# A change to a kernel

A Trainium2 kernel in Tile. Each change is traced through the code before it is run; then its result is given, and at the end why.

## The inputs

From the reference program:

~~~python
D_MODEL = 1024
BATCH = 1
SEQ = 1024
DEPTH = 1
D_MIX = 2 * D_MODEL
ATTN_WIDTH = D_MIX // 2
SB_HEAD_DIM = 64
SB_HEADS = ATTN_WIDTH // SB_HEAD_DIM
SB_BLOCK = 128
SSD_WIDTH = D_MIX - ATTN_WIDTH
SSD_HEAD_DIM = 64
SSD_HEADS = SSD_WIDTH // SSD_HEAD_DIM
SSD_GROUPS = 2
SSD_STATE = 128
SSD_CONV_K = 4
SSD_CHUNK = 128
SSD_CONV_CH = SSD_WIDTH + 2 * SSD_GROUPS * SSD_STATE
IN_SPLITS = (ATTN_WIDTH, ATTN_WIDTH, ATTN_WIDTH, SSD_WIDTH, SSD_WIDTH,
             SSD_GROUPS * SSD_STATE, SSD_GROUPS * SSD_STATE, SSD_HEADS)
D_IN = sum(IN_SPLITS)
MEM_LEN = 256
XA_HEADS = 4
XA_HEAD_DIM = D_MODEL // XA_HEADS
D_FF = 2816
EPS = 1e-6
kernel_name = "hybrid_sb_ssd_macaron_layer"
_drawn_inputs = setup_inputs
def setup_inputs(seed: int = 0) -> dict:
    key = jax.random.key(seed)
    ks = iter(jax.random.split(key, 40))
    def w(shape, fan_in):
        return jax.random.normal(next(ks), (DEPTH,) + shape, jnp.float32) * fan_in ** -0.5
    def gain(n):
        return 1.0 + 0.02 * jax.random.normal(next(ks), (DEPTH, n), jnp.float32)
    x = jax.random.normal(next(ks), (BATCH, SEQ, D_MODEL), jnp.float32)
    mem = jax.random.normal(next(ks), (BATCH, MEM_LEN, D_MODEL), jnp.float32)
    dt0 = jnp.exp(jax.random.uniform(next(ks), (DEPTH, SSD_HEADS), jnp.float32,
                                     math.log(1e-3), math.log(1e-1)))
    dt_bias = dt0 + jnp.log(-jnp.expm1(-dt0))
    a_log = jnp.log(jax.random.uniform(next(ks), (DEPTH, SSD_HEADS), jnp.float32, 1.0, 16.0))
    return {
        "x": x, "mem": mem,
        "ffn1_pre_g": gain(D_MODEL),
        "ffn1_w_gu": w((D_MODEL, 2 * D_FF), D_MODEL),
        "ffn1_w_down": w((D_FF, D_MODEL), D_FF),
        "ffn1_post_g": gain(D_MODEL),
        "mix_pre_g": gain(D_MODEL),
        "w_in": w((D_MODEL, D_IN), D_MODEL),
        "conv_w": w((SSD_CONV_K, SSD_CONV_CH), SSD_CONV_K),
        "conv_b": 0.02 * jax.random.normal(next(ks), (DEPTH, SSD_CONV_CH), jnp.float32),
        "dt_bias": dt_bias,
        "a_log": a_log,
        "d_skip": 1.0 + 0.1 * jax.random.normal(next(ks), (DEPTH, SSD_HEADS), jnp.float32),
        "ssd_norm_g": gain(SSD_WIDTH),
        "attn_norm_g": gain(ATTN_WIDTH),
        "w_out": w((D_MIX, D_MODEL), D_MIX),
        "mix_post_g": gain(D_MODEL),
        "xa_pre_g": gain(D_MODEL),
        "mem_g": gain(D_MODEL),
        "xa_wq": w((D_MODEL, D_MODEL), D_MODEL),
        "xa_wkv": w((D_MODEL, 2 * D_MODEL), D_MODEL),
        "xa_wo": w((D_MODEL, D_MODEL), D_MODEL),
        "xa_post_g": gain(D_MODEL),
        "ffn2_pre_g": gain(D_MODEL),
        "ffn2_w_gu": w((D_MODEL, 2 * D_FF), D_MODEL),
        "ffn2_w_down": w((D_FF, D_MODEL), D_FF),
        "ffn2_post_g": gain(D_MODEL),
    }
def setup_inputs(seed=0):
    import zlib
    import numpy as np
    out = dict(_drawn_inputs(seed))
    spreads = {}
    factors = {'ffn1_pre_g': 3.666,
     'ffn1_post_g': 5.249,
     'mix_pre_g': 3.197,
     'conv_b': 3.94,
     'ssd_norm_g': 5.686,
     'attn_norm_g': 5.826,
     'mix_post_g': 4.117,
     'xa_pre_g': 4.922,
     'mem_g': 3.336,
     'xa_post_g': 17.598,
     'ffn2_pre_g': 30.755,
     'ffn2_post_g': 45.034,
     'd_skip': 8.0}
    for name, (base, spread) in spreads.items():
        noise = np.random.default_rng([zlib.crc32(name.encode()), seed]).standard_normal(out[name].shape)
        drawn = base * np.exp(spread * noise) if base else spread * noise
        out[name] = __import__('jax').numpy.asarray(drawn.astype(out[name].dtype))
    for name, factor in factors.items():
        out[name] = (out[name] * factor).astype(out[name].dtype)
    return out
~~~

## The kernel

This version passes the check below. Parts that the changes do not touch are left out, as marked.

~~~python
from contextlib import ExitStack, contextmanager
import numpy as np
import concourse.bacc as bacc
import concourse.bass as bass
import concourse.tile as tile
from concourse import mybir
from concourse.bass_utils import run_bass_kernel_spmd
F32 = mybir.dt.float32
F32R = mybir.dt.float32r
BF16 = mybir.dt.bfloat16
AF = mybir.ActivationFunctionType
ALU = mybir.AluOpType
AX = mybir.AxisListType
PSUM = bass.MemoryType.PSUM
P = 128
S = 1024
H = 512
KT = 8
D_MODEL = 1024
NFF = 22
MEM = 256
EPS = 1e-6
BIG = 131072.0
PARAMS = [
# ... lines 25 to 29 left out
PCOL = {}
# ... lines 31 to 34 left out
NPAR = _c
NOSYNC = mybir.DependencyInfo(mybir.DependencyClass.NoSync, mybir.DependencyReason.DATA)
class Kern:
    def __init__(self, nc, tc, ap):
        self.nc, self.tc, self.ap = nc, tc, ap
        self.uid = 0
        self.clock = 0.0
        self.prev = None
        self.floating = None
        self.pins = []
        self.later = []
        self.inlater = False
    def nm(self, base):
        self.uid += 1
        return f"{base}_{self.uid}"
    def t(self, pool, shape, dt, tag, bufs=None):
        kw = {} if bufs is None else {"bufs": bufs}
        return pool.tile(shape, dt, tag=tag, name=self.nm(tag), **kw)
    @contextmanager
    def pools(self, tag, left, right):
        with ExitStack() as st:
            def pool(n, **kw):
                return st.enter_context(
                    self.tc.tile_pool(name=self.nm(tag + n), bufs=1, reuse_waits="tile", **kw)
                )
            yield [pool(n) for n in left] + [pool(n, side="right") for n in right] + [pool("ps", space=PSUM)]
    def par(self, name, i=0, n=1):
        c, _ = PCOL[name]
        return self.params[:, c + i : c + i + n]
    def _after(self, ins, prev):
        self.tc.add_manual_dep(ins, prev.name, NOSYNC, reason="order on TensorE")
# ... lines 66 to 81 left out
    def kp(self, inst):
        if self.inlater:
            self.tc.keep_in_program_order(inst)
    def run_later(self, upto):
        self.inlater = True
        self.later.sort(key=lambda x: x[0])
        while self.later and self.later[0][0] <= upto:
            self.later.pop(0)[1]()
        self.inlater = False
    def mm(self, out, lhsT, rhs, start, stop):
        n = 1
        for d in out.shape[1:]:
            n *= d
        dt = rhs.dtype
        cost = n * 0.422 * (4 if dt == F32 else 1)
        if dt == F32R and n < 256:
            cost = 213.0
        self._pe(self.nc.tensor.matmul(out, lhsT, rhs, start=start, stop=stop), cost)
    def tr(self, out, src, ident=None):
        self._pe(self.nc.tensor.transpose(out, src, self.ident if ident is None else ident), 109.0)
    @contextmanager
    def pinned(self, at):
        self.floating = []
        yield
        if self.floating:
            self.pins.append((at, self.floating[0]))
        self.floating = None
    @staticmethod
    def run_all(gen):
        for _ in gen:
            pass
    def merge(self, a, ta, b, tb):
        ca = cb = 0.0
        live = [True, True]
        while live[0] or live[1]:
            i = 0 if live[0] and (not live[1] or ca * tb <= cb * ta) else 1
            t0 = self.clock
            try:
                next((a, b)[i])
            except StopIteration:
                live[i] = False
            d = self.clock - t0
            if i == 0:
                ca += d
            else:
                cb += d
    def wtile(self, src, gain):
        nc = self.nc
        raw = self.t(self.wp, [P, KT, P], F32, "wraw", bufs=2)
        nc.sync.dma_start(out=raw, in_=src)
        if gain is not None:
            nc.gpsimd.tensor_tensor(
                out=raw, in0=raw, in1=gain.unsqueeze(2).to_broadcast([P, KT, P]), op=ALU.mult
            )
        hi = self.t(self.wp, [P, KT, P], F32R, "whi", bufs=3)
        lo = self.t(self.wp, [P, KT, P], F32R, "wlo", bufs=3)
        self.split(hi, lo, raw)
        return hi, lo
    def wstream(self, srcs, ahead=1):
        q = []
        srcs = list(srcs)
        while srcs or q:
            while srcs and len(q) <= ahead:
                q.append(self.wtile(*srcs.pop(0)))
            yield q.pop(0)
    def split(self, hi, lo, src, eng=None):
        self.kp(self.nc.scalar.copy(hi, src))
        self.kp(
            (eng or self.nc.vector).tensor_tensor(out=lo, in0=src, in1=hi.bitcast(F32), op=ALU.subtract)
        )
    def mm3(self, ps, pairs, first=True, last=True):
        n = len(pairs)
        for i, (wh, wl, xh, xl) in enumerate(pairs):
            self.mm(ps, wh, xh, first and i == 0, False)
            self.mm(ps, wh, xl, False, False)
            self.mm(ps, wl, xh, False, last and i == n - 1)
    def proj(self, w, hh):
        wh, wl = w
        ps = self.t(self.mmp, [P, H], F32, "mm")
        for k in range(KT):
            self.mm3(
                ps, [(wh[:, k, :], wl[:, k, :], self.XH[hh][k], self.XL[hh][k])], k == 0, k == KT - 1
            )
            yield
        return ps
    def kvproj(self, w, mh, ml):
        wh, wl = w
        ps = self.t(self.mmp, [P, H], F32, "mm")[:, 0:MEM]
        for k in range(KT):
            self.mm3(
                ps, [(wh[:, k, :], wl[:, k, :], mh[k // 4][:, k % 4, :], ml[k // 4][:, k % 4, :])],
                k == 0, k == KT - 1,
            )
            if k % 2 == 1:
                yield
        return ps
    def proj_now(self, w, hh):
        g = self.proj(w, hh)
        while True:
            try:
                next(g)
            except StopIteration as e:
                return e.value
    def rms_cols(self, groups, c, ones=None, r2=None):
        nc = self.nc
        ps = self.t(self.msp, [P, H], F32, "ms", bufs=1)
        nb = 0
        for accs in groups:
            for b in range(accs[0].shape[1] // P):
                for i, acc in enumerate(accs):
                    self.mm(
                        ps[:, nb : nb + 1], acc[:, b * P : (b + 1) * P],
                        (self.ones if ones is None else ones)[: acc.shape[0], 0:1], i == 0, i == len(accs) - 1,
                    )
                nb += 1
        if r2 is not None:
            self.kp(nc.vector.tensor_tensor(out=c, in0=ps[:, 0:nb], in1=r2, op=ALU.mult))
            self.kp(nc.vector.tensor_tensor(out=c, in0=c, in1=r2, op=ALU.mult))
            self.kp(nc.scalar.activation(c, c, AF.Sqrt, bias=self.eps))
        else:
            self.kp(nc.scalar.activation(c, ps[:, 0:nb], AF.Sqrt, bias=self.eps))
        self.kp(nc.vector.reciprocal(c, c))
        if r2 is not None:
            self.kp(nc.vector.tensor_tensor(out=c, in0=c, in1=r2, op=ALU.mult))
    def rms_rows(self, c, r):
        nc = self.nc
        pool, tag = self.msp, "ms"
        nb = c.shape[1]
        dg = self.t(self.tp, [P, 4, P], F32, "dg", bufs=1)
        self.kp(
            nc.vector.tensor_tensor(
                out=dg[:, 0:nb, :], in0=self.ident[:, :].unsqueeze(1).to_broadcast([P, nb, P]),
                in1=c.unsqueeze(2).to_broadcast([P, nb, P]), op=ALU.mult,
            )
        )
        ps = self.t(pool, [P, H], F32, tag, bufs=1)
        self.mm(ps[:, 0 : nb * P], self.one, dg[:, 0:nb, :].rearrange("p a b -> p (a b)"), True, True)
        self.kp(nc.scalar.copy(r, ps[:, 0 : nb * P]))
    def sumsq(self, accs, i, src):
        nc = self.nc
        if i < 2:
            self.kp(nc.scalar.square(accs[i], src))
        else:
            sq = self.t(self.tp, [P, H], F32, f"sq{i % 2}")[:, 0 : src.shape[-1]]
            self.kp(nc.scalar.square(sq, src))
            eng = nc.gpsimd if i % 2 else nc.vector
            self.kp(eng.tensor_tensor(out=accs[i % 2], in0=accs[i % 2], in1=sq, op=ALU.add))
    def new_accs(self, n=H):
        return [self.t(self.fp, [P, H], F32, f"acc{i}")[:, 0:n] for i in range(2)]
    def xl(self, hh, dt):
        return self.t(self.xp, [P, H], dt, f"xl{hh}", bufs=KT + 1)
    def resid(self, hh, step, start=0):
        def one(d):
            XH, XL = self.XH[hh][d].bitcast(F32), self.XL[hh][d].bitcast(F32)
            self.XL[hh][d] = self.xl(hh, F32)
            self.kp(self.nc.gpsimd.tensor_tensor(out=self.XL[hh][d], in0=XH, in1=XL, op=ALU.add))
        self.later += [(self.clock + start + step * d, lambda d=d: one(d)) for d in range(KT)]
    def post(self, hh, gname, r2, out=None, step=None, cs=slice(0, H)):
        nc = self.nc
        n = cs.stop - cs.start
        nb = n // P
        accs = self.new_accs(n)
        for d in range(KT):
            self.sumsq(accs, d, self.F[hh][d][:, cs])
        c = self.t(self.tp, [P, 4], F32, "cpost", bufs=2)[:, 0:nb]
        r = self.t(self.fp, [P, H], F32, "rpost", bufs=1)[:, 0:n]
        def cols():
            self.rms_cols([accs], c, r2=None if r2 is None else r2[:, cs.start // P : cs.stop // P])
        def rows():
            self.rms_rows(c, r)
        def apply(d):
            F = self.F[hh][d][:, cs]
# ... lines 254 to 257 left out
            )
            self.kp(nc.vector.tensor_tensor(out=F, in0=F, in1=self.XL[hh][d][:, cs], op=ALU.add))
            if out is not None:
                nc.sync.dma_start(out=out[d, :, hh * H + cs.start : hh * H + cs.stop], in_=F)
                return
            self.XL[hh][d] = self.xl(hh, F32R)
            self.split(self.XH[hh][d], self.XL[hh][d], F, nc.gpsimd if d % 2 == 0 else nc.vector)
        accs2 = []
        def presum(d):
            if d == 0:
                accs2.extend(self.new_accs())
            self.sumsq(accs2, d, self.F[hh][d])
        T0 = self.clock
        if step is None:
            with self.pinned(T0 + 2500):
                cols()
            with self.pinned(T0 + 6000):
                rows()
            for d in range(KT):
                apply(d)
            if out is None:
                for d in range(KT):
                    presum(d)
                self.pre(hh, accs2, T0 + 23000, T0 + 28000)
            return
        t1, t2, t3 = (6000, 11000, 14000) if step > 2500 else (4500, 9000, 11000)
        q = [(t1, cols), (t2, rows)]
        for d in range(KT):
            t = t3 + step * d
            q.append((t, lambda d=d: apply(d)))
            if out is None:
                q.append((t + 800, lambda d=d: presum(d)))
        if out is None:
            c2 = self.t(self.rp, [P, 4], F32, f"cpre{hh}", bufs=2)
            r2_ = self.t(self.rp, [P, H], F32, f"rpre{hh}", bufs=1)
            q.append((t + t1 + 4000, lambda: self.rms_cols([accs2], c2)))
            q.append((t + t2 + 4000, lambda: self.rms_rows(c2[:, :], r2_)))
            self.next_norm = (r2_, c2)
        self.later += [(T0 + t, f) for t, f in q]
    def flush(self, hh):
        self.run_later(float("inf"))
        self.R[hh], self.C[hh] = self.next_norm
    def pre(self, hh, accs, t1, t2):
        c = self.t(self.rp, [P, 4], F32, f"cpre{hh}", bufs=2)
        r = self.t(self.rp, [P, H], F32, f"rpre{hh}", bufs=1)
        with self.pinned(t1):
            self.rms_cols([accs], c)
        with self.pinned(t2):
            self.rms_rows(c[:, :], r)
        self.R[hh], self.C[hh] = r, c
    def rows_of(self, c, tag, pool, bufs=1):
        r = self.t(pool, [P, c.shape[1] * P], F32, tag, bufs=bufs)
        self.rms_rows(c, r)
        return r
    def dtile(self, src):
        raw = self.t(self.dp, [P, 2, 256], F32, "draw", bufs=2)
        self.nc.sync.dma_start(out=raw, in_=src)
        wh = self.t(self.dp, [P, 2, 256], F32R, "dhi", bufs=self.db)
        wl = self.t(self.dp, [P, 2, 256], F32R, "dlo", bufs=self.db)
        self.split(wh, wl, raw)
        return wh, wl
    def down(self, blocks, halves, first, cs=slice(0, H)):
        nc = self.nc
        n = cs.stop - cs.start
        for q in range(4):
            ws = [self.dtile(src[q]) for src, _ in blocks]
            out = [
                (2 * q + dd, hh, slice(dd * P, (dd + 1) * P), self.t(self.dnp, [P, H], F32, "dn", bufs=4)[:, 0:n])
                for dd in range(2) for hh in halves
            ]
            ks = [(i, k) for i in range(len(blocks)) for k in range(2)]
            for j, (i, k) in enumerate(ks):
                for d, hh, c, ps in out:
                    xh, xl = blocks[i][1][(k, hh)]
                    self.mm3(
                        ps, [(ws[i][0][:, k, c], ws[i][1][:, k, c], xh[:, cs], xl[:, cs])], j == 0, j == len(ks) - 1
                    )
                    if j < len(ks) - 1:
                        continue
                    F = self.F[hh][d][:, cs]
                    if first:
                        nc.vector.tensor_copy(F, ps)
                    else:
                        nc.vector.tensor_tensor(out=F, in0=F, in1=ps, op=ALU.add)
    def new_F(self):
        self.F = [[self.t(self.fp, [P, H], F32, f"F{hh}{d}") for d in range(KT)] for hh in range(2)]
    def ffn(self, wgu, wdn, gpre, gpost, out=None, begin=None):
        nc = self.nc
        with self.pools("ff", ["a"], ["f"]) as (sp, fp, dnp):
# ... lines 347 to 349 left out
            NB = NFF // 2
            def gate(ps, hh):
                t = self.t(sp, [P, H], F32, "ft", bufs=2)
                nc.vector.tensor_tensor(out=t, in0=ps, in1=self.R[hh], op=ALU.mult)
                nc.scalar.activation(t, t, AF.Silu)
                return t
            def up(t, ps):
                nc.vector.tensor_tensor(out=t, in0=t, in1=ps, op=ALU.mult)
                hi = self.t(sp, [P, H], F32R, "hhi", bufs=7)
                lo = self.t(sp, [P, H], F32R, "hlo", bufs=7)
                self.split(hi, lo, t, nc.gpsimd)
                return hi, lo
            def one(f, hh, act):
                t = gate(self.proj_now(next(W), hh), hh)
                act[(f, hh)] = up(t, self.proj_now(next(W), hh))
            def both(f, act):
                w = next(W)
                ts = [gate(self.proj_now(w, hh), hh) for hh in range(2)]
                w = next(W)
                for hh in range(2):
                    act[(f, hh)] = up(ts[hh], self.proj_now(w, hh))
            idx = list(range(4 * NB))
            if begin is None:
                idx = [0, 1, 2, 3, 4, 5] + [0, 1, 2, 3, 4, 5] + idx[6:]
            idx += idx[-4:]
            W = [(wgu[i], g) for i in idx]
            act = {}
            if begin is None:
                W = self.wstream(W)
# ... lines 379 to 384 left out
            else:
# ... lines 386 to 395 left out
                W = self.wstream(W[3:])
# ... lines 397 to 430 left out
    def ssd(self):
        nc, ap = self.nc, self.ap
        g = self.par("mix_pre_g", 0, 8)
        with self.pools("ss", ["a"], ["b"]) as (ep, sp, pp):
            def evac(ps, u, hh):
                nc.vector.tensor_tensor(out=u[:, hh * H : (hh + 1) * H], in0=ps, in1=self.R[hh], op=ALU.mult)
            def conv(u, ti, out):
                nc.scalar.activation(
                    out, u, AF.Identity, scale=self.par("conv_w", 4 * ti + 3), bias=self.par("conv_b", ti)
                )
                for k in range(3):
                    o = out[:, 3 - k : S]
                    nc.vector.scalar_tensor_tensor(
                        out=o, in0=u[:, 0 : S - 3 + k], scalar=self.par("conv_w", 4 * ti + k), in1=o,
                        op0=ALU.mult, op1=ALU.add,
                    )
            def silu(tiles):
                for x in tiles:
                    nc.scalar.activation(x, x, AF.Silu)
            def conv_tile(w, ti, tag, bufs):
                u = self.t(ep, [P, S], F32, "u", bufs=2)
                for hh in range(2):
                    evac((yield from self.proj(w, hh)), u, hh)
                out = self.t(sp, [P, S], F32, tag, bufs=bufs)
                conv(u, ti, out)
                return out
            def z_tile(w):
                out = self.t(ep, [P, S], F32, "zs", bufs=3)
                for hh in range(2):
                    evac((yield from self.proj(w, hh)), out, hh)
                return out
            def dt_weights():
                raw = self.t(ep, [P, KT, 16], F32, "dtraw")
                nc.sync.dma_start(out=raw, in_=ap["w_dt"])
                nc.gpsimd.tensor_tensor(
                    out=raw, in0=raw, in1=g.unsqueeze(2).to_broadcast([P, KT, 16]), op=ALU.mult
                )
                w2 = self.t(ep, [P, KT, 32], F32R, "dtw")
                self.split(w2[:, :, 0:16], w2[:, :, 16:32], raw)
                return w2
            def dt_half(w2, dtT, hh):
                ps = self.t(self.mmp, [32, H], F32, "mm")
                for k in range(KT):
                    self.mm(ps, w2[:, k, :], self.XH[hh][k], k == 0, False)
                    self.mm(ps, w2[:, k, :], self.XL[hh][k], False, k == KT - 1)
                nc.vector.tensor_tensor(
                    out=dtT[:, hh * H : (hh + 1) * H], in0=ps, in1=self.R[hh][0:32, :], op=ALU.mult
                )
# ... lines 479 to 540 left out
            def bc(Bt, Ct):
                cbm = self.t(sp, [P, 8, P], F32, "cbm")
                Bl = self.t(sp, [P, 8, P], F32, "Bl")
                for c in range(8):
                    cs = slice(c * P, (c + 1) * P)
                    ps = self.t(pp, [P, 2, P], F32, "seg", bufs=2)
                    self.mm(ps[:, 0, :], Bt[:, cs], Ct[:, cs], True, True)
                    self.tr(ps[:, 1, :], Bt[:, cs])
                    nc.vector.tensor_tensor(out=cbm[:, c, :], in0=ps[:, 0, :], in1=self.tri, op=ALU.mult)
                    nc.scalar.copy(Bl[:, c, :], ps[:, 1, :])
                    yield
                return Ct, cbm, Bl
            def early(qd, c):
# ... lines 554 to 563 left out
                L = self.t(sp, [P, 4, P], F32, "L", bufs=2)
                nc.scalar.activation(L, seg, AF.Relu, scale=-1.0)
                nc.scalar.activation(L, L, AF.Exp, scale=-1.0)
                E = ed = None
                if c > 0:
                    es = self.t(pp, [P, 4, P], F32, "seg", bufs=2)
                    self.mm(es, self.side[rs], rb[rs], True, True)
                    E = self.t(sp, [P, 4, P], F32, "E", bufs=2)
# ... lines 572 to 583 left out
                M = self.t(sp, [P, 4, P], F32, "M", bufs=2)
# ... lines 585 to 643 left out
            def gates():
                while ready and ("z", ready[0]) in env:
                    qd = ready.pop(0)
                    if qd % 2 == 0:
                        if qd == 2:
                            group_norm(0)
                        yacc[:] = [self.t(sp, [P, H], F32, f"yacc{hh}") for hh in range(2)]
                    gate(qd)
# ... lines 652 to 666 left out
            def group_norm(gr):
                c = self.norm_c[gr] = self.t(self.rp, [P, 8], F32, f"cy{gr}")
                self.rms_cols([[y] for y in yacc], c, ones=self.ones512)
# ... lines 670 to 710 left out
            W = self.wstream(
                [(ap["w_ssd"][i], g) for i in range(24)] + [(ap["w_kv"][i], gm) for i in range(8)]
            )
            def fill_some(gen, n):
                for _ in range(n):
                    next(gen)
                    yield
# ... lines 718 to 747 left out
            dt_half(dtw, dtT, 0)
            for i, ti in enumerate((8, 10, 0, 1)):
                evac(self.proj_now(next(W), 1), us[i], 1)
                if i == 0:
# ... lines 752 to 759 left out
            def first():
                env["dt"] = dt_sums(*dt_wide)
                yield
                env["g", 0] = yield from bc(*outs[0:2])
# ... lines 764 to 768 left out
            self.run_all(keys(5, 8))
            group_norm(1)
    def attention(self):
        nc, ap = self.nc, self.ap
        g = self.par("mix_pre_g", 0, 8)
        with self.pools("at", ["o", "a"], []) as (op, sp, pp):
            turn = [0]
            def tr_tile(shape):
                turn[0] = (turn[0] + 1) % 3
                if turn[0]:
                    return self.t(pp, shape, F32, "tr", bufs=2)
                return self.t(self.msp, shape, F32, "ms", bufs=1)
            oacc = self.t(op, [64, S], F32, "oacc")
            gm = self.par("mem_g", 0, 8)
            W = self.wstream(
                [(ap["w_qkv"][i], g) for i in range(24)] + [(ap["w_kv"][8 + i], gm) for i in range(8)]
            )
            heads = {}
            def inproj(p):
                Q = [self.t(sp, [P, S], F32R, "q", bufs=3) for _ in range(2)]
                K = [self.t(sp, [P, S], F32R, "k", bufs=3) for _ in range(2)]
                V = [self.t(sp, [P, 8, P], F32R, "v", bufs=3) for _ in range(2)]
                QL = self.t(sp, [P, S], F32R, "ql", bufs=2)
                heads[p] = (Q, K, V, QL)
                def evac(ps, hh):
                    t = self.t(sp, [P, H], F32, "ev", bufs=2)
                    nc.vector.tensor_tensor(out=t, in0=ps, in1=self.R[hh], op=ALU.mult)
                    return t
                def vtr(hh, t):
                    ps = tr_tile([P, 4, P])
                    for j in range(4):
                        self.tr(ps[:, j, :], t[:, j * P : (j + 1) * P])
                    src = ps[:, :, :].rearrange("p j (a d) -> p a j d", a=2)
                    for a in range(2):
                        self.split(
                            V[a][:, 4 * hh : 4 * hh + 4, 0:64], V[a][:, 4 * hh : 4 * hh + 4, 64:128], src[:, a]
                        )
                def qevac(t, sl):
                    for a in range(2):
                        own = slice(a * 64, a * 64 + 64)
                        for d in range(2):
                            nc.scalar.copy(Q[a][d * 64 : d * 64 + 64, sl], t[own, :])
                        nc.vector.tensor_tensor(
                            out=QL[own, sl], in0=t[own, :], in1=Q[a][own, sl].bitcast(F32), op=ALU.subtract
                        )
                def kevac(t, sl):
                    for a in range(2):
                        own, other = slice(a * 64, a * 64 + 64), slice(64 - a * 64, 128 - a * 64)
                        nc.scalar.copy(K[a][own, sl], t[own, :])
                        nc.vector.tensor_tensor(
                            out=K[a][other, sl], in0=t[own, :], in1=K[a][own, sl].bitcast(F32), op=ALU.subtract
                        )
                h0, h1 = slice(0, H), slice(H, S)
                wq = next(W)
                qevac(evac((yield from self.proj(wq, 0)), 0), h0)
# ... lines 824 to 838 left out
            def scores(p, a, c):
                Q, K = (x[a] for x in heads[p][:2])
                QL = heads[p][3]
                own = slice(a * 64, a * 64 + 64)
                A = []
                for i in (2 * c, 2 * c + 1):
                    Wd = (i + 1) * P
                    w0 = Wd if Wd <= 512 else P * ((i + 2) // 2)
                    nb = self.t(sp, [P, S + 1], F32, "nb", bufs=2)
                    be = self.t(sp, [P, S], F32, "be", bufs=4)
                    tsl = slice(i * P, (i + 1) * P)
                    for s0, s1 in ((0, w0), (w0, Wd)):
                        n = s1 - s0
# ... lines 852 to 857 left out
                        if last:
                            self.mm(z[:, n - P : n], self.identb, self.maskb, False, True)
                        nc.scalar.activation(nb[:, s0:s1], z[:, 0:n], AF.Sigmoid, scale=-0.125)
                        nc.scalar.activation(be[:, s0:s1], z[:, 0:n], AF.Sigmoid, scale=0.125)
                    nc.gpsimd.memset(nb[:, Wd : Wd + 1], 1.0)
                    nc.vector.tensor_tensor_scan(
                        out=nb[:, 0:Wd][:, ::-1], data0=nb[:, 0:Wd][:, ::-1], data1=nb[:, 0:Wd][:, ::-1],
                        initial=1.0, op0=ALU.mult, op1=ALU.bypass,
                    )
                    (nc.gpsimd if i % 2 == 0 else nc.vector).tensor_tensor(
                        out=be[:, 0:Wd], in0=be[:, 0:Wd], in1=nb[:, 1 : Wd + 1], op=ALU.mult
                    )
                    A.append(be)
                    yield
                return A
            def finish(p, a, c, av):
                both = self.t(self.tp, [P, H], F32, "sq0")[0:64, :]
                tl, o = both[:, 0:256], both[:, 256:512]
                nc.scalar.copy(tl, av[64:128, :])
                nc.vector.tensor_tensor(out=o, in0=av[0:64, :], in1=tl, op=ALU.add)
                csl = slice(c * 256, (c + 1) * 256)
                nc.sync.dma_start(out=self.mix_d[p][a * 64 : a * 64 + 64, csl], in_=o)
                if p == 0 and a == 0:
                    nc.scalar.square(oacc[:, csl], o)
                else:
                    nc.scalar.square(tl, o)
                    nc.gpsimd.tensor_tensor(out=oacc[:, csl], in0=oacc[:, csl], in1=tl, op=ALU.add)
            box = {}
            def transpose(p, a, c, A, jj):
                edge = jj == c
                tr = tr_tile([P, 4, P])
                ath = self.t(sp, [P, 4, P], F32R, "ath", bufs=4)
                atl = self.t(sp, [P, 4, P], F32R, "atl", bufs=4)
                first = 1 if edge else 0
                if edge:
                    for x in (ath, atl):
                        nc.gpsimd.memset(x[:, 0, :].bitcast(F32), 0.0)
                for n in range(first, 4):
                    b = 2 * jj + 1 - n // 2
                    self.tr(tr[:, n, :], A[n % 2][:, b * P : (b + 1) * P])
                self.split(ath[:, first:4, :], atl[:, first:4, :], tr[:, first:4, :])
                def prod():
                    V = heads[p][2][a]
                    if jj == 0:
                        box["av"] = self.t(self.mmp, [P, H], F32, "mm")[:, 0:256]
                    av = box["av"]
                    for j in range(2):
                        x = slice(2 - 2 * j, 4 - 2 * j)
                        for src in (ath, atl):
                            self.mm(
                                av, V[:, 2 * jj + j, :], src[:, x, :].rearrange("p a b -> p (a b)"),
                                jj == 0 and j == 0 and src is ath, edge and j == 1 and src is atl,
                            )
                    if edge:
                        finish(p, a, c, av)
                return prod
            prods = []
            pend = []
            def drain(n):
                while len(prods) > n:
                    prods.pop(0)[1]()
                    yield
            def values(p, a, c, A):
                for jj in range(c + 1):
                    prods.append((p, transpose(p, a, c, A, jj)))
                    yield
                    yield from drain(3)
            def units(p):
                for a in range(2):
                    for c in range(4):
                        A = yield from scores(p, a, c)
                        if pend:
                            yield from values(*pend.pop())
                        pend.append((p, a, c, A))
            def mem_prep():
                m = [self.t(sp, [P, 4, MEM], F32R, t, bufs=n) for t, n in (("q", 3), ("k", 3), ("v", 3), ("ql", 2))]
                for q in range(2):
                    for i in range(2):
                        raw = self.t(sp, [P, 2, MEM], F32, "ev", bufs=2)
                        nc.sync.dma_start(out=raw, in_=ap["memT"][:, 4 * q + 2 * i : 4 * q + 2 * i + 2, :])
                        self.split(m[q][:, 2 * i : 2 * i + 2, :], m[2 + q][:, 2 * i : 2 * i + 2, :], raw)
                return m[0:2], m[2:4]
            def memory_values(mh, ml):
                rm = self.t(self.tp, [P, H], F32, "sq1")[:, 0:MEM]
                self.rms_rows(self.mem_c[:, :], rm)
                yield
                for n in range(8):
                    ps = yield from self.kvproj(next(W), mh, ml)
                    t = self.t(sp, [P, H], F32, "ev", bufs=2)[:, 0:MEM]
                    nc.vector.tensor_tensor(out=t, in0=ps, in1=rm, op=ALU.mult)
                    pend_v.append((n, t))
                    if n > 0:
                        vout(*pend_v.pop(0))
                        yield
                vout(*pend_v.pop(0))
            pend_v = []
            def vout(n, t):
                pt = tr_tile([P, 2, P])
                for m in range(2):
                    self.tr(pt[:, m, :], t[:, m * P : (m + 1) * P])
                o = self.t(op, [P, 4, P], F32R, "vo")
                self.split(o[:, 0:2, :], o[:, 2:4, :], pt)
                cc = slice((n % 2) * P, (n % 2) * P + P)
                for j in range(2):
                    nc.sync.dma_start(
                        out=self.kv_d[n // 2][2 + j].bitcast(F32)[:, :, cc], in_=o[:, 2 * j : 2 * j + 2, :].bitcast(F32)
                    )
            def tail():
                yield from units(7)
                yield from values(*pend.pop())
                yield from drain(0)
            self.run_all(inproj(0))
            for p in range(7):
                self.merge(units(p), 24000, inproj(p + 1), 32500)
            mem, last = mem_prep(), tail()
            while not pend or pend[0][0] < 7 or any(p < 7 for p, _ in prods):
                next(last)
            self.merge(last, 22000, memory_values(*mem), 18000)
            c = self.norm_c[2] = self.t(self.rp, [P, 8], F32, "ca")
            with self.pinned(self.clock + 5000):
                self.rms_cols([[oacc]], c)
    def mix_out(self):
        nc, ap = self.nc, self.ap
        with self.pools("mo", ["r", "a"], ["f"]) as (rp, sp, fp0, dnp):
            self.F = [
                [self.t(fp, [P, H], F32, f"F{hh}{d}") for d in range(KT)] for hh, fp in enumerate((fp0, self.fp))
            ]
            ga, gs = self.par("attn_norm_g", 0, 8), self.par("ssd_norm_g", 0, 8)
            W = self.wstream(
                [(ap["w_out"][8 * part + d], gs if part else ga) for _ in range(2) for part in (1, 0) for d in range(8)],
                ahead=1,
            )
            def load(kt, hh):
                raw = self.t(sp, [P, H], F32, "oraw", bufs=4)
                nc.sync.dma_start(out=raw, in_=self.mix_d[kt][:, hh * H : (hh + 1) * H])
                hi = self.t(sp, [P, H], F32R, "ohi", bufs=10)
                lo = self.t(sp, [P, H], F32R, "olo", bufs=10)
                self.split(hi, lo, raw)
                return hi, lo
            passes = [(hh, part) for hh in range(2) for part in (1, 0)]
            acts = {}
            def prefetch(n, k):
                if n < 4:
                    hh, part = passes[n]
                    acts.setdefault(n, []).append(load(8 * part + k, hh))
            def norm_row(i, hh, at):
                r = self.t(rp, [P, H], F32, f"rn{i}")
                with self.pinned(self.clock + at):
                    self.rms_rows(self.norm_c[i][:, 4 * hh : 4 * hh + 4], r)
                return r
            for k in range(8):
                prefetch(0, k)
            R = {0: norm_row(0, 0, 6500), 1: norm_row(1, 0, 8000)}
            self.resid(0, 8000)
            for n, (hh, part) in enumerate(passes):
                X = acts.pop(n)
                if not part:
                    R[2] = norm_row(2, hh, 1000)
                for d0 in range(0, 8, 2):
                    ws = [next(W), next(W)]
                    ps = {}
                    for kk in range(2):
                        for j in range(2):
# ... lines 1021 to 1030 left out
                            F = self.F[hh][d0 + j]
                            if part and kk == 0:
                                nc.vector.tensor_tensor(out=F, in0=ps[j], in1=R[0], op=ALU.mult)
                            else:
                                t = self.t(self.tp, [P, H], F32, "sq0")
                                nc.vector.tensor_tensor(out=t, in0=ps[j], in1=R[1 if part else 2], op=ALU.mult)
                                nc.gpsimd.tensor_tensor(out=F, in0=F, in1=t, op=ALU.add)
                    prefetch(n + 1, d0)
                    prefetch(n + 1, d0 + 1)
                if n == 1:
                    R = {0: norm_row(0, 1, 500), 1: norm_row(1, 1, 1500)}
# ... lines 1042 to 1048 left out
    def xattn(self):
        nc, ap = self.nc, self.ap
        g = self.par("xa_pre_g", 0, 8)
        with self.pools("xf", ["a", "b"], []) as (sp, sp2, pp):
            wq = [(ap["w_q"][i], g) for i in range(8)]
            wo = [(ap["w_o"][i], None) for i in range(8)]
            W = self.wstream(wq + wq[0:4] + wo + wq[4:8] + wo)
            K, V, q, p, o = {}, {}, {}, {}, {0: [], 1: []}
            def load(d, s, tag, bufs, n0):
                d[s] = [self.t(sp, [P, 2, MEM], F32R, f"{tag}{n}", bufs=bufs) for n in range(2)]
                for n in range(2):
                    nc.gpsimd.dma_start(out=d[s][n], in_=self.kv_d[s % 4][n0 + n])
            scale = []
            def qproj(s):
                hh = s // 4
                q[s] = []
                for i in range(2):
                    ps = yield from self.proj(next(W), hh)
                    hi = self.t(sp, [P, H], F32R, "qh", bufs=4)
                    lo = self.t(sp, [P, H], F32R, "ql", bufs=4)
                    self.split(hi, lo, ps)
                    q[s].append((hi, lo))
            def scores(s):
                KH, KL = K[s]
# ... lines 1073 to 1092 left out
            def values(s):
                VH, VL = V[s]
# ... lines 1095 to 1113 left out
            def zip_(*gens):
                gens = list(gens)
                while gens:
                    for x in list(gens):
                        try:
                            next(x)
                            yield
                        except StopIteration:
                            gens.remove(x)
            def out_part(ps, w, hh, k0, k1):
                for k in range(k0, k1):
                    self.mm3(ps, [(w[0][:, k, :], w[1][:, k, :], *o[hh][k])], k == 0, k == 7)
                    yield
            def out_parts(k0, k1, n=2):
                for i in range(n):
                    yield from out_part(ps[i], ws[i], 1, k0, k1)
            def out_copy(ps, hh):
                F = self.t(self.fp, [P, H], F32, f"F1{len(self.F[hh])}")
                nc.scalar.copy(F, ps)
                self.F[hh].append(F)
# ... lines 1134 to 1185 left out
    def run(self):
        nc, tc, ap = self.nc, self.tc, self.ap
        with tc.tile_pool(name="const", bufs=1) as cp, tc.tile_pool(name="state", bufs=1, reuse_waits="tile") as xp, \
                tc.tile_pool(name="rp", bufs=1) as rp, tc.tile_pool(name="tp", bufs=1) as tp, \
                tc.tile_pool(name="wp", bufs=1, reuse_waits="tile") as wp, \
                tc.tile_pool(name="mmp", bufs=3, space=PSUM) as mmp, \
                tc.tile_pool(name="msp", bufs=1, space=PSUM) as msp:
            self.rp, self.tp, self.mmp, self.msp = rp, tp, mmp, msp
            self.params = self.t(cp, [P, NPAR], F32, "params")
            nc.sync.dma_start(out=self.params, in_=ap["params"])
            self.XH = [[self.t(xp, [P, H], F32R, f"xh{hh}{d}") for d in range(KT)] for hh in range(2)]
            self.xp, self.wp = xp, wp
            self.XL = [[self.xl(hh, F32R) for d in range(KT)] for hh in range(2)]
            self.R, self.C = [None, None], [None, None]
            self.ident = self.t(cp, [P, P], F32, "ident")
            self.tri = self.t(cp, [P, P], F32, "tri")
            self.ones = self.t(cp, [P, 1], F32, "ones")
            self.ones512 = self.t(cp, [P, 1], F32, "ones512")
            self.onesr = self.t(cp, [P, P], F32R, "onesr")
            self.side = self.t(cp, [P, P], F32R, "side")
            self.identb = self.t(cp, [P, P], BF16, "identb")
            self.maskb = self.t(cp, [P, P], BF16, "maskb")
            self.eps = self.t(cp, [P, 1], F32, "eps")
            nc.gpsimd.memset(self.eps, EPS)
            nc.gpsimd.memset(self.ones, 1.0 / D_MODEL)
            nc.gpsimd.memset(self.ones512, 1.0 / 512.0)
            self.one = self.onesr.bitcast(F32)
            nc.gpsimd.memset(self.one, 1.0)
            def consts():
                cst = self.t(self.fp, [P, 3, P], F32, "rpost")
                nc.sync.dma_start(out=cst, in_=ap["consts"])
                nc.scalar.copy(self.ident, cst[:, 0, :])
                nc.scalar.copy(self.tri, cst[:, 1, :])
                nc.vector.tensor_copy(self.side, self.par("sel", 5).to_broadcast([P, P]))
                nc.scalar.copy(self.identb, cst[:, 0, :])
                nc.scalar.copy(self.maskb, cst[:, 2, :])
                for n in ("ffn1_post_g", "ffn2_post_g"):
                    g = self.par(n, 0, 8)
                    nc.vector.tensor_scalar(out=g, in0=g, scalar1=0.5, scalar2=None, op0=ALU.mult)
            def load_x(hh):
                accs = self.new_accs()
                for d in range(KT):
                    x = self.F[hh][d]
                    nc.sync.dma_start(out=x, in_=ap["xT"][d, :, hh * H : (hh + 1) * H])
                    self.split(self.XH[hh][d], self.XL[hh][d], x)
                    self.sumsq(accs, d, x)
                return accs
            def begin(step):
                if step == 0:
                    self.acc0 = load_x(0)
                else:
                    consts()
                    self.pre(0, self.acc0, 4000, 8000)
                    self.pre(1, load_x(1), 24000, 28000)
# ... lines 1240 to 1247 left out
            with tc.tile_pool(name="f", bufs=1, reuse_waits="tile", side="right") as self.fp:
# ... lines 1249 to 1251 left out
def _consts():
    i = np.arange(P)
    ident = (i[:, None] == i[None, :]).astype(np.float32)
    tri = (i[:, None] <= i[None, :]).astype(np.float32)
    mask = np.where(i[None, :] >= i[:, None], np.float32(-BIG), np.float32(0.0)).astype(np.float32)
    return np.ascontiguousarray(np.stack([ident, tri, mask], axis=1))
def _select():
    i = np.arange(P) % 32
    n = i // 4
    one, hi = n % 2 == 0, n // 2 % 2 == 0
    cols = [one & hi, one & ~hi, ~one, ~one & hi, ~one & ~hi, one]
    cols = [c.astype(np.float32) for c in cols]
    cols[3], cols[4] = -cols[3], -cols[4]
    return np.stack(cols + [(i % 4 == h).astype(np.float32) for h in range(4)], axis=1)
def _tiles(w, cols):
    k = w.shape[0]
    r = w.reshape(k // P, P, w.shape[1])
    return np.ascontiguousarray(np.stack([r[:, :, c : c + P].transpose(1, 0, 2) for c in cols]))
def _dtiles(w):
    k = w.shape[0]
    return np.ascontiguousarray(w.reshape(k // 256, 2, P, 4, 256).transpose(0, 3, 2, 1, 4))
def _cols(v):
    return v.reshape(-1, P).T
def _layout(inp):
# ... lines 1276 to 1279 left out
    for n, w in PARAMS:
# ... lines 1281 to 1287 left out
        elif n in ("dt_bias", "a_log"):
            par.append(np.tile(v[None, :], (P, 1)))
# ... lines 1290 to 1315 left out
def build(arrays):
    nc = bacc.Bacc("TRN2", target_bir_lowering=False, num_devices=1)
    ap = {
        n: nc.dram_tensor(f"in_{n}", v.shape, mybir.dt.from_np(v.dtype), kind="ExternalInput").ap()
        for n, v in arrays.items()
    }
    ap["out"] = nc.dram_tensor("out_h", (KT, P, S), F32, kind="ExternalOutput").ap()
    with tile.TileContext(nc) as tc:
        Kern(nc, tc, ap).run()
    return nc
def kernel(**inputs):
    arrays = _layout(inputs)
    nc = build(arrays)
    r = run_bass_kernel_spmd(nc, [{f"in_{n}": v for n, v in arrays.items()}], core_ids=[0])
    out = np.asarray(r.results[0]["out_h"]).reshape(D_MODEL, S)
    return np.ascontiguousarray(out.T).reshape(1, S, D_MODEL)
~~~

## The check

Each version is built for the chip and then run in the instruction-level simulator with its race detector on. The run must end, and the outputs must be finite and agree with the reference within bounds. A version can fail by a data race, a semaphore race, a deadlock, NaN or inf, wrong values, a read of memory that it has not written, or a refusal by the build. The simulator fills memory that was never written with NaN and refuses most reads of bytes that still belong to an earlier tile. Tile gives a tile its slot at its first write; tiles of one tag take their slots in the order in which the code first writes them, while other ready work may be reordered; a deadlock over slots is found when the kernel is built.

## Change 1, to the kernel above

~~~diff
--- before.py
+++ after.py
@@ -186,12 +186,12 @@
         nc = self.nc
         ps = self.t(self.msp, [P, H], F32, "ms", bufs=1)
         nb = 0
-        for accs in groups:
+        for g, accs in enumerate(groups):
+            w = ones[g] if isinstance(ones, list) else self.ones if ones is None else ones
             for b in range(accs[0].shape[1] // P):
                 for i, acc in enumerate(accs):
                     self.mm(
-                        ps[:, nb : nb + 1], acc[:, b * P : (b + 1) * P],
-                        (self.ones if ones is None else ones)[: acc.shape[0], 0:1], i == 0, i == len(accs) - 1,
+                        ps[:, nb : nb + 1], acc[:, b * P : (b + 1) * P], w, i == 0, i == len(accs) - 1
                     )
                 nb += 1
         if r2 is not None:
@@ -305,10 +305,6 @@
         with self.pinned(t2):
             self.rms_rows(c[:, :], r)
         self.R[hh], self.C[hh] = r, c
-    def rows_of(self, c, tag, pool, bufs=1):
-        r = self.t(pool, [P, c.shape[1] * P], F32, tag, bufs=bufs)
-        self.rms_rows(c, r)
-        return r
     def dtile(self, src):
         raw = self.t(self.dp, [P, 2, 256], F32, "draw", bufs=2)
         self.nc.sync.dma_start(out=raw, in_=src)
@@ -778,7 +774,7 @@
                 if turn[0]:
                     return self.t(pp, shape, F32, "tr", bufs=2)
                 return self.t(self.msp, shape, F32, "ms", bufs=1)
-            oacc = self.t(op, [64, S], F32, "oacc")
+            oacc = self.t(op, [P, H], F32, "oacc")
             gm = self.par("mem_g", 0, 8)
             W = self.wstream(
                 [(ap["w_qkv"][i], g) for i in range(24)] + [(ap["w_kv"][8 + i], gm) for i in range(8)]
@@ -871,17 +867,19 @@
                     yield
                 return A
             def finish(p, a, c, av):
-                both = self.t(self.tp, [P, H], F32, "sq0")[0:64, :]
-                tl, o = both[:, 0:256], both[:, 256:512]
+                both = self.t(self.tp, [P, H], F32, "sq0")
+                tl, o = both[0:64, 0:256], both[0:64, 256:512]
+                rows, cols = slice(c // 2 * 64, c // 2 * 64 + 64), slice(c % 2 * 256, c % 2 * 256 + 256)
+                acc, sq = oacc[rows, cols], both[rows, 0:256]
                 nc.scalar.copy(tl, av[64:128, :])
                 nc.vector.tensor_tensor(out=o, in0=av[0:64, :], in1=tl, op=ALU.add)
                 csl = slice(c * 256, (c + 1) * 256)
                 nc.sync.dma_start(out=self.mix_d[p][a * 64 : a * 64 + 64, csl], in_=o)
                 if p == 0 and a == 0:
-                    nc.scalar.square(oacc[:, csl], o)
+                    nc.scalar.square(acc, o)
                 else:
-                    nc.scalar.square(tl, o)
-                    nc.gpsimd.tensor_tensor(out=oacc[:, csl], in0=oacc[:, csl], in1=tl, op=ALU.add)
+                    nc.scalar.square(sq, o)
+                    nc.gpsimd.tensor_tensor(out=acc, in0=acc, in1=sq, op=ALU.add)
             box = {}
             def transpose(p, a, c, A, jj):
                 edge = jj == c
@@ -955,7 +953,7 @@
                 pt = tr_tile([P, 2, P])
                 for m in range(2):
                     self.tr(pt[:, m, :], t[:, m * P : (m + 1) * P])
-                o = self.t(op, [P, 4, P], F32R, "vo")
+                o = self.t(op, [P, 4, P], F32R, "vo", bufs=2)
                 self.split(o[:, 0:2, :], o[:, 2:4, :], pt)
                 cc = slice((n % 2) * P, (n % 2) * P + P)
                 for j in range(2):
@@ -975,7 +973,7 @@
             self.merge(last, 22000, memory_values(*mem), 18000)
             c = self.norm_c[2] = self.t(self.rp, [P, 8], F32, "ca")
             with self.pinned(self.clock + 5000):
-                self.rms_cols([[oacc]], c)
+                self.rms_cols([[oacc], [oacc]], c, ones=self.ones64)
     def mix_out(self):
         nc, ap = self.nc, self.ap
         with self.pools("mo", ["r", "a"], ["f"]) as (rp, sp, fp0, dnp):
@@ -1199,16 +1197,18 @@
             self.R, self.C = [None, None], [None, None]
             self.ident = self.t(cp, [P, P], F32, "ident")
             self.tri = self.t(cp, [P, P], F32, "tri")
-            self.ones = self.t(cp, [P, 1], F32, "ones")
-            self.ones512 = self.t(cp, [P, 1], F32, "ones512")
+            small = self.t(cp, [P, 5], F32, "small")
+            self.ones, self.ones512, self.eps, *self.ones64 = (small[:, i : i + 1] for i in range(5))
             self.onesr = self.t(cp, [P, P], F32R, "onesr")
             self.side = self.t(cp, [P, P], F32R, "side")
             self.identb = self.t(cp, [P, P], BF16, "identb")
             self.maskb = self.t(cp, [P, P], BF16, "maskb")
-            self.eps = self.t(cp, [P, 1], F32, "eps")
             nc.gpsimd.memset(self.eps, EPS)
             nc.gpsimd.memset(self.ones, 1.0 / D_MODEL)
             nc.gpsimd.memset(self.ones512, 1.0 / 512.0)
+            for i in range(2):
+                nc.gpsimd.memset(self.ones64[i], 0.0)
+                nc.gpsimd.memset(self.ones64[i][i * 64 : i * 64 + 64], 1.0 / D_MODEL)
             self.one = self.onesr.bitcast(F32)
             nc.gpsimd.memset(self.one, 1.0)
             def consts():
~~~

### Trace

1. The hunks, in order.
- `rms_cols`: the moving operand becomes `w`, chosen per group (`ones[g]` for a list), and the slice `[: acc.shape[0], 0:1]` goes.
- `rows_of` is removed.
- `oacc` goes from [64, S] to [P, H] in pool `op`.
- `finish`: chunk `c` goes to rows `c//2*64..+64` and columns `c%2*256..+256` of `oacc`. The squares go to `sq = both[rows, 0:256]` in tag `sq0`.
- `vo`: bufs 1 to 2.
- The final norm becomes `rms_cols([[oacc], [oacc]], c, ones=self.ones64)`.
- Constants: `ones`, `ones512`, `eps` and two `ones64` columns become slices of `small` [P, 5], with four new GpSimd memsets.

2. Does the unpacking give what `rms_cols` tests for? The generator yields five [P, 1] slices. The first three go to `ones`, `ones512` and `eps`. The starred target collects columns 3 and 4 into a Python list, so `isinstance(ones, list)` is true only for the attention call. With `ones=None` the conditional gives `self.ones`, and with `ones=self.ones512` it gives that slice. The name `g` inside `rms_cols` hides nothing used there.

3. Does dropping the slice break a contraction size? Both operands must cover the same partitions, and `w` always has 128. `new_accs` gives [P, H] tiles with column slices, `yacc` is [P, H], and `oacc` is now [P, H]. The one 64-row accumulator was the old `oacc`. The call that makes `mem_c` is not printed. The printed calls all match at K = 128.

4. Who writes the new constants before the first read? For i = 0, `memset(self.ones64[0], 0.0)` writes column 3 on 128 partitions, then rows 0..63 get 1/1024. For i = 1, column 4 is zeroed and rows 64..127 get 1/1024. Could the second memset pass the first on GpSimd? The Trainium skill (GPSIMD Engine Reference) warns that one Q7 core may start the next instruction while another is still writing, but each core serves its own 16 partitions. Rows 64..127 belong to cores 4 to 7 in both memsets, so each core writes its zero before its value. Tile also records the overlap as a write after write. Start partitions 0 and 64 with 64 rows stay in range. `eps` is written before any `Sqrt` reads it, and a [P, 1] slice as a bias already occurs in `conv` through `self.par`. All five columns are written by the memsets, and nothing rewrites them in the printed lines.

5. `finish`, first trip: p = 0, a = 0, c = 0. `rows` = 0:64 and `cols` = 0:256. The copy brings `av[64:128]` to `tl`, the add fills `o`, and `square(acc, o)` writes `oacc[0:64, 0:256]`. c = 1 writes [0:64, 256:512]. c = 2 has `rows` = 64:128 and `cols` = 0:256. c = 3 writes [64:128, 256:512]. The four rectangles cover the whole [128, 512] tile, so no byte is left unwritten when the 128-row matmuls read it.

6. Is an ACTIVATE from partitions 0..63 to 64..127 legal? Input and output have 64 partitions each, starting at 0 and 64, each stepping one row. The neighbouring `nc.scalar.copy(tl, av[64:128, :])` moves 64 partitions between the same two starts in the other direction, and `qevac` copies from `t[own, :]` to `Q[a][d * 64 : ...]`, including 0 to 64 in SBUF. So the form is exercised in this direction too.

7. Later trips: p = 0, a = 1, c = 0 has `sq` = `both[0:64, 0:256]`, exactly the bytes of `tl`. The square overwrites `tl` after the Vector add read it. That is a write after read across engines on one tile, tracked by Tile. For c = 2, `sq` = `both[64:128, 0:256]`, fresh bytes of the same tile. ScalarE writes it and GpSimd reads it, a tracked read after write. The GpSimd add has `acc` and `sq` both on rows 64..127, so its inputs and output share partitions. The last trip, p = 7, a = 1, c = 3, adds into [64:128, 256:512].

8. Does `sq0` keep the upper half alive long enough? The tile is allocated as full [P, H], as before, with bufs = 1. Its release depends on all accessors, the GpSimd read and the DMA of `o` included. Reading only `sq`, just written, leaves no stale bytes read. The other users of the tag have the same shape, so the slot size is unchanged. Could the wider use add a slot cycle? One tile per `finish` is still taken in the same code order, so no slot wait is added.

9. Column order of the result. Group 0 runs b = 0..3 with `w` = `ones64[0]`. It sums rows 0..63, which hold chunks 0 and 1, and fills `ps` columns 0..3 for positions 0..511. Group 1 sums rows 64..127, chunks 2 and 3, into columns 4..7 for 512..1023. `nb` ends at 8, equal to the width of `ca`, and `norm_row(2, hh, ...)` takes `4*hh:4*hh+4`. The unwanted half is multiplied by 0.0, which is harmless because those squares are finite. Scale 1/1024 matches the old `ones`.

10. PSUM bits. Each column has one matmul with start true and stop true, since each group holds a single accumulator. The PSUM page of the Trainium skill says `first_mm` clears bits over the bank, not data, so the earlier columns keep their sums. The number of matmuls (8) and the cost passed to `_pe` stay as before. Both operands are F32.

11. Space. `oacc` falls from 4096 to 2048 bytes per partition, and `vo` rises from 2048 to 4096. The pool `op` stays at 6144 bytes. Four small constant tiles become one, so the const pool does not grow.

12. `vo` with two slots: n = 0 and n = 1 take different slots, and n = 2 waits for both DMAs of n = 0. Each tile is written fully by `split` before its DMAs. This only loosens the waits.

13. Removal of `rows_of`: no printed line calls it. `memory_values` and `norm_row` call `rms_rows` themselves. Some bodies are left out, so a hidden caller cannot be excluded, but no printed line points to one.

14. Weighing. The riskiest new access is the 128-row read of `oacc`, with the mapping of chunks to halves. It is closed by `rows, cols = slice(c // 2 * 64, ...)`, which covers the whole tile during p = 0, a = 0, and by the group order [0, 1]. No fault is found on the printed lines, and the forecast is a pass. The remaining doubt lies in left-out callers of `rows_of` or `rms_cols`.

Verdict before the run: it passes the check (chance of passing: 93 in 100).

### Result

The version passed the check.

## Why change 1 passed

A near version failed with a data race:

~~~text
PsumBankConflict: PSUM bank conflict (core 0): PE WRITE(ms_2881_14819) and the earlier PE WRITE(ms_2881_14819) both use PSUM bank 3, partitions 0-31, and nothing orders them: the earlier instruction is PE instruction #8174 and engine PE is only synchronized with PE instructions through #8146. PSUM collision: two Tensor Engine matmuls from different row tiles (stationary operands at SBUF partitions 0 and 64, tiling mode 64x128) write the same PSUM bank quadrant (partitions 0-127 and 0-127) without ordering. The PE array runs different row tiles of one tiling mode concurrently; on trn2 this is NRT error 1004 (PSUM_COLLISION) at 4 or more fp32 columns per matmul and silently wrong sums at 1-2 c [cut]
~~~

From that version to this one (the hunks that bear on the fault; one other is left out):

~~~diff
--- before.py
+++ after.py
@@ -183,15 +183,14 @@
             except StopIteration as e:
                 return e.value
-    def rms_cols(self, groups, c, ones=None, r2=None, rows_of=None):
+    def rms_cols(self, groups, c, ones=None, r2=None):
         nc = self.nc
         ps = self.t(self.msp, [P, H], F32, "ms", bufs=1)
         nb = 0
         for g, accs in enumerate(groups):
-            rows = slice(0, P) if rows_of is None else rows_of[g]
+            w = ones[g] if isinstance(ones, list) else self.ones if ones is None else ones
             for b in range(accs[0].shape[1] // P):
                 for i, acc in enumerate(accs):
                     self.mm(
-                        ps[:, nb : nb + 1], acc[:, b * P : (b + 1) * P],
-                        (self.ones if ones is None else ones)[rows, 0:1], i == 0, i == len(accs) - 1,
+                        ps[:, nb : nb + 1], acc[:, b * P : (b + 1) * P], w, i == 0, i == len(accs) - 1
                     )
                 nb += 1
@@ -977,8 +972,7 @@
                 next(last)
             self.merge(last, 22000, memory_values(*mem), 18000)
-            halves = [slice(0, 64), slice(64, 128)]
             c = self.norm_c[2] = self.t(self.rp, [P, 8], F32, "ca")
             with self.pinned(self.clock + 5000):
-                self.rms_cols([[oacc[h]] for h in halves], c, rows_of=halves)
+                self.rms_cols([[oacc], [oacc]], c, ones=self.ones64)
     def mix_out(self):
         nc, ap = self.nc, self.ap
@@ -1204,14 +1198,16 @@
             self.ident = self.t(cp, [P, P], F32, "ident")
             self.tri = self.t(cp, [P, P], F32, "tri")
-            self.ones = self.t(cp, [P, 1], F32, "ones")
-            self.ones512 = self.t(cp, [P, 1], F32, "ones512")
+            small = self.t(cp, [P, 5], F32, "small")
+            self.ones, self.ones512, self.eps, *self.ones64 = (small[:, i : i + 1] for i in range(5))
             self.onesr = self.t(cp, [P, P], F32R, "onesr")
             self.side = self.t(cp, [P, P], F32R, "side")
             self.identb = self.t(cp, [P, P], BF16, "identb")
             self.maskb = self.t(cp, [P, P], BF16, "maskb")
-            self.eps = self.t(cp, [P, 1], F32, "eps")
             nc.gpsimd.memset(self.eps, EPS)
             nc.gpsimd.memset(self.ones, 1.0 / D_MODEL)
             nc.gpsimd.memset(self.ones512, 1.0 / 512.0)
+            for i in range(2):
+                nc.gpsimd.memset(self.ones64[i], 0.0)
+                nc.gpsimd.memset(self.ones64[i][i * 64 : i * 64 + 64], 1.0 / D_MODEL)
             self.one = self.onesr.bitcast(F32)
             nc.gpsimd.memset(self.one, 1.0)
~~~

The place most easily broken is the norm over `oacc`, whose rows 0:64 hold chunks 0 and 1 and rows 64:128 hold chunks 2 and 3. In `self.mm(ps[:, nb : nb + 1], acc[:, b * P : (b + 1) * P], w, ...)` the stationary operand is the `acc` block.

The near version passed `[[oacc[h]] for h in halves]`, so stationary operands started at SBUF partitions 0 and 64. All eight matmuls wrote one column each of a single `ms` tile, with nothing ordering the two row tiles. The message names exactly that: "different row tiles", mode 64x128, bank 3. It gives #8174 as the earlier instruction's number, and none for the later one. Since the two stationary operands start at partitions 0 and 64, the pair is a matmul of group 0 and one of group 1.

This version passes `[[oacc], [oacc]]` with `ones=self.ones64`. Every matmul reads 128 rows from partition 0, so there is only one row tile. The half is chosen by the moving column, which is 0.0 on 64 rows and `1.0 / D_MODEL` on the other 64. The four rectangles of `finish` fill all of `oacc` during p = 0, a = 0, so the zeros multiply finite squares.

The rule stands in the message and on the PSUM page: different row tiles of one tiling mode must not write one bank quadrant at the same time. TensorE queue order does not ensure that. The page and the message both give silently wrong sums at 1-2 columns; for this kernel that is not run on a chip.

The trace in hindsight. Steps 3, 5 and 9 carried the forecast: K = 128 throughout, full coverage of `oacc`, and the right column order. No step asked which row tile the two groups use, the risk that the near version met; "K = 128" was used only to match operand sizes.

Step 4 is false: "Rows 64..127 belong to cores 4 to 7 in both memsets". Cores count from the operand's start partition, so the memset of `self.ones64[1][64:128]` runs on cores 0 to 3, while the full-height zero memset wrote those rows on cores 4 to 7. Two different cores write the same bytes, so the order needs a wait. The passing run raised no complaint; the chip is not run.

Step 11 miscounts: three small constant tiles (`ones`, `ones512` and `eps`) become one, not four. Its conclusion that the const pool does not grow is not affected.

The result settles step 13's doubt about a hidden caller of `rows_of`, and step 3's about the unprinted call that makes `mem_c`.

To carry over. When an accumulator is folded onto two partition halves and then reduced by matmul, check the start partition of each stationary operand: slices at 0 and 64 are different row tiles and, in one tiling mode, must not write one PSUM bank quadrant unordered, while a 128-row operand with a zero-masked moving column stays in one tile.
